# A change to a kernel

A Trainium2 kernel in raw Bass. Each change is traced through the code before it is run; then its result is given, and at the end why.

## The inputs

From the reference program:

~~~python
D_MODEL = 1024
BATCH = 1
SEQ = 256
DEPTH = 1
DEC_BATCH = 8
DEC_SEQ = 8
PAST_LEN = 2048
PAGE_SIZE = 128
N_META = 16
D_MIX = D_MODEL
C_A = D_MIX // 2
HEAD_A = 64
H_A = C_A // HEAD_A
C_B = D_MIX - C_A
CONV_W = 31
D_DECAY_LORA = 64
D_AAA_LORA = 64
D_GATE_LORA = 128
SHIFT_COLS = 3 * C_A + D_DECAY_LORA + D_AAA_LORA + D_GATE_LORA
IN_COLS = SHIFT_COLS + 2 * C_B
N_EXPERTS = 32
TOP_K = 4
D_FF = D_MODEL
SWIGLU_LIMIT = 7.0
SWIGLU_ALPHA = 1.702
MOE_BLOCK = 128
RMS_EPS = 1e-5
LN_EPS = 1e-5
GN_EPS = 64e-5
kernel_name = "rwkv7_conformer_conv_moe_hybrid_step"
~~~

The reference program's inputs, by name, type and shape:

~~~text
x_prompt: float32 [1, 256, 1024]
x_sample: float32 [8, 8, 1024]
state_wkv: float32 [1, 8, 8, 64, 64]
state_shift: float32 [1, 8, 1792]
state_conv: float32 [1, 8, 30, 512]
meta_tokens: float32 [16, 1024]
norm_mix: float32 [1, 1024]
w_in: float32 [1, 1024, 2816]
tshift_mu: float32 [1, 1792]
decay_w0: float32 [1, 512]
decay_w2: float32 [1, 64, 512]
iclr_a0: float32 [1, 512]
iclr_a2: float32 [1, 64, 512]
gate_g2: float32 [1, 128, 512]
k_k: float32 [1, 512]
k_a: float32 [1, 512]
r_k: float32 [1, 8, 64]
lnx_w: float32 [1, 512]
lnx_b: float32 [1, 512]
glu_b: float32 [1, 1024]
dw_weight: float32 [1, 31, 512]
dw_bias: float32 [1, 512]
conv_ln_w: float32 [1, 512]
conv_ln_b: float32 [1, 512]
w_out: float32 [1, 1024, 1024]
norm_ffn: float32 [1, 1024]
w_router: float32 [1, 1024, 32]
b_router: float32 [1, 32]
w_gate: float32 [1, 32, 1024, 1024]
b_gate: float32 [1, 32, 1024]
w_up: float32 [1, 32, 1024, 1024]
b_up: float32 [1, 32, 1024]
w_down: float32 [1, 32, 1024, 1024]
b_down: float32 [1, 32, 1024]
norm_final: float32 [1024]
~~~

## The kernel

This version passes the check below. Parts that the changes do not touch are left out, as marked.

~~~python
from contextlib import ExitStack
import concourse.bass as bass
from concourse import mybir
ALU = mybir.AluOpType
ACT = mybir.ActivationFunctionType
AX = mybir.AxisListType
F32 = mybir.dt.float32
BF16 = mybir.dt.bfloat16
I32 = mybir.dt.int32
U32 = mybir.dt.uint32
P = 128
DM = 1024
KC = DM // P
# ... lines 14 to 18 left out
TILES = [(0, 128), (128, 128), (256, NT - 256)]
# ... lines 20 to 35 left out
C = 64
# ... lines 37 to 44 left out
def build(nc, a):
    ctx = ExitStack()
    with ctx:
# ... lines 48 to 57 left out
        bank = ctx.enter_context(nc.psum_tensor("bank", [P, 8, 512], F32))
# ... lines 59 to 79 left out
        def b3(ap, n):
            return ap.unsqueeze(2).broadcast_to([ap.shape[0], ap.shape[1], n])
        def b2(ap, n):
            return ap.unsqueeze(1).broadcast_to([ap.shape[0], n, ap.shape[1]])
# ... lines 84 to 98 left out
        bias2 = take(2, DM, dt=BF16)
        cursor[0] = bias_at + 3 * CA
        expert_row = take(NE)
        gffn = take(KC)
# ... lines 103 to 131 left out
        def load_unit(sp, t):
# ... lines 133 to 138 left out
            else:
                u = OUT_ORDER[t - UNITS_IN]
                src = a["w_out"][0].rearrange("(c p) n -> p c n", p=P)[:, 2 * u:2 * u + 2, :]
                sp.dma_start(slot(t, DM), src).then_inc(unit_landed[slot_no(t)], 16)
# ... lines 143 to 153 left out
        xt = take(3, DM)
# ... lines 155 to 176 left out
        junk = [flat(v)[:, 0:DM] for v in (rT, kT, vT)]
# ... lines 178 to 206 left out
        a_index = {cb: i for i, cb in enumerate(cb for cb in order if cb < NBA)}
        at_block = {cb: n for n, cb in enumerate(order)}
# ... lines 209 to 217 left out
        def load_vectors(eng, first, last):
            for k in range(first, last):
# ... lines 220 to 225 left out
        with nc.Block() as block:
# ... lines 227 to 275 left out
            def _(act):
# ... lines 277 to 351 left out
                for t, (t0, n) in enumerate(TILES):
# ... lines 353 to 415 left out
            def _(pe):
                M = nc.tensor
                pe.wait_ge(R["consts_done"], 1)
                def idle_product(n):
                    for _ in range(n):
                        mm = M.matmul(bank[:, 6, 384:512], ones, ones, start=True, stop=True)
                    return mm
                idle_product(4)
                pe.wait_ge(R["g_in"], 16)
                M.transpose(bank[:, 7, 400:400 + KC], vrow[0:KC, 0, :], ident[0:KC, 0:KC]).then_inc(R["g_turned"], 1)
                idle_product(2)
                for i, (t0, n) in enumerate(TILES):
                    pe.wait_ge(x_in[i], 32 if i != 1 else 16)
                    for c in range(KC):
                        if i == 0 and c == KC - 1:
                            pe.wait_ge(R["g_copied"], 1)
                        mm = M.transpose(bank[:, c, t0:t0 + n], xt[0:n, i, P * c:P * c + P], ident[0:n, 0:n])
# ... lines 433 to 435 left out
                for i, (t0, n) in enumerate(TILES):
                    mm = M.matmul(bank[:, 7, t0:t0 + n], ones[0:n, :], rdiag[0:n, i, 0:n], start=True, stop=True)
                mm.then_inc(R["rbc_done"], 1)
                pe.wait_ge(R["xkeep_ready"], 2)
                idle_product(2).then_inc(R["idle_done"], 1)
# ... lines 441 to 479 left out
                for t, (t0, n) in enumerate(TILES):
                    M.matmul(bank[0:n, 4 + t, :], lor_tanh[:, t0:t0 + n], loraw[0:65, 0, :], start=True, stop=True)\
# ... lines 482 to 495 left out
                def cumulate(j):
                    for t, (t0, n) in enumerate(TILES):
                        w = 2 * (t // 2)
                        M.matmul(bank[:, 4 + 2 * (j % 2), t0:t0 + n], LDtok[0:n, t, P * j:P * j + P],
                                 cmask[0:n, w + 1, 0:n], start=True, stop=True)
                        mm = M.matmul(bank[:, 5 + 2 * (j % 2), t0:t0 + n], LDtok[0:n, t, P * j:P * j + P],
# ... lines 502 to 569 left out
            def _(dve):
# ... lines 571 to 582 left out
                for i, (t0, n) in enumerate(TILES):
# ... lines 584 to 591 left out
                V.tensor_scalar(small[:, 0:3], small[:, 8:11], 1.0 / DM, RMS_EPS, ALU.mult, ALU.add)\
# ... lines 593 to 595 left out
                V.tensor_tensor(rdiag, b2(ident, 3), b3(small[:, 12:15], P), ALU.mult).then_inc(R["rdiag_ready"], 1)
# ... lines 597 to 651 left out
                def conv_steps():
                    for k, (h, tap, r) in enumerate((h, tap, r) for h in range(2) for tap in range(CW) for r in range(2)):
# ... lines 654 to 810 left out
        S = {n: lsem("scan_" + n) for n in names}
        plan = [(l, p) for l in range(1, 6) for p in range(NP3) if l <= max(LAST[2 * p], LAST[2 * p + 1])]
        number = {x: k for k, x in enumerate(plan)}
        plan_t = [(l, p) for l, p in plan if l < max(LAST[2 * p], LAST[2 * p + 1])]
        number_t = {x: k for k, x in enumerate(plan_t)}
# ... lines 816 to 842 left out
        def scan_pool(pool):
# ... lines 844 to 857 left out
            s4 = seq4.unsqueeze(1).unsqueeze(3).broadcast_to([P, NPAIR, 4, HD])
            T.tensor_tensor(Kx, Ktok[2][:, 1].unsqueeze(2).broadcast_to([P, NPAIR, 4, HD]), s4, ALU.mult)
            T.tensor_tensor(Bx, Btok[2][:, 1].unsqueeze(2).broadcast_to([P, NPAIR, 4, HD]), s4, ALU.mult)\
                .then_inc(S["kx_ready"], 1)
            T.tensor_tensor(diagG, identc.unsqueeze(1).unsqueeze(1).broadcast_to([P, NPAIR, NSEQ, HD]),
                            eL[:, :, SM + SL - 1:NT:SL].unsqueeze(3).broadcast_to([P, NPAIR, NSEQ, HD]), ALU.mult)\
# ... lines 864 to 903 left out
        def scan_pe(pe):
            M = nc.tensor
            def turn(b, p, srcs):
                for q in range(2):
                    n = SZ[2 * p + q]
                    src, ts = srcs[q]
                    for j in range(NPAIR):
                        for i in range(2):
                            mm = M.matmul(bank2(b)[64 * i:64 * i + n, q, j, :], src[64 * i:64 * i + 64, j, ts:ts + n],
                                          ident[64 * i:64 * i + 64, 64 * i:64 * i + 64], start=True, stop=True)
                return mm
            M.transpose(bank[0:NBA * (1 + NSEQ), 7, 0:P], lastc[:, :], ident).then_inc(S["last_turned"], 1)
            for p in range(NP3):
                turn(3 + p, p, [(vT, CH[2 * p]), (vT, CH[2 * p + 1])]).then_inc(S["v_turned"], 1)
            for p in range(NP3):
# ... lines 919 to 923 left out
                turn(0, p, [(kT, CH[2 * p]), (Khat, 0) if p == 2 else (kT, CH[2 * p + 1])])\
                    .then_inc(S["kt_turned"], 1)
                turn(1, p, [(bT, CH[2 * p]), (Bhat, 0) if p == 2 else (bT, CH[2 * p + 1])])\
# ... lines 927 to 1026 left out
            def each(b, lhs, rhs, n_out, n_free, first, last):
                for j in range(NPAIR):
                    for i in range(2):
                        mm = M.matmul(bank1(b)[64 * i:64 * i + n_out, j, 0:n_free], lhs(i, j), rhs(i, j),
                                      start=(first and j == 0), stop=(last and j == NPAIR - 1))
# ... lines 1032 to 1114 left out
        def scan_dve(dve):
# ... lines 1116 to 1120 left out
            g_end = eL[:, :, SM + SL - 1:NT:SL].unsqueeze(3).broadcast_to([P, NPAIR, NSEQ, SL])
# ... lines 1122 to 1125 left out
            for p in range(NP3):
                for q in range(2):
                    w = int(2 * p + q == 5)
                    dve.wait_ge(S["sk_done"], 2 * p + q + 1)
                    V.tensor_tensor(MK[p][:, q], bankw(2 + q),
                                    msel[:, w].unsqueeze(1).broadcast_to([P, NPAIR, 2, C]), ALU.mult)\
# ... lines 1132 to 1162 left out
            for c in range(5):
# ... lines 1164 to 1170 left out
                g_end = eL[:, :, ts + n - 1:ts + n].broadcast_to([P, NPAIR, C])
# ... lines 1172 to 1178 left out
        h = at_word(0, 3, DM)
# ... lines 1180 to 1182 left out
        xT = at_word(3072, 4, 2, C)
# ... lines 1184 to 1187 left out
        xg = at_word(5504, 512)
# ... lines 1189 to 1195 left out
        fin = at_word(8000, 3, DM)
        acc = at_word(13440, 3, DM)
        xTk = at_word(13440, KC, NT)
        gfin = at_word(16512, DM)
# ... lines 1200 to 1204 left out
        lg4 = at_word(30336, NT)
        sq4 = at_word(30848, NT)
        ycg = at_word(31184, 4, NT)
        gT32 = at_word(31744, NT)
        Pm0 = at_word(32080, 3, C)
        Pg = at_word(32080, 3, 2, C)
        Pm = at_word(32528, 3, C)
        esel = at_word(32720, C, dt=BF16)
        rk = at_word(32752, 3)
        over = [7424]
        def bit(*shape, dt=F32):
            n = 1
            for d in shape:
                n *= d
            v = at_word(over[0], *shape, dt=dt)
            over[0] += (n + 1) // 2 if dt == BF16 else n
            assert over[0] <= 8000
            return v
        logits = bit(3, NE)
        best = bit(3, 8)
        left = bit(3, NE)
        top = bit(3, 8)
        ex = bit(3, NE)
        esum = bit(3)
        erec = bit(3)
        mask = bit(3, NE, dt=BF16)
        cnt, extra, incA, incB, exc = bit(NE), bit(NE), logits[:, 0, :], logits[:, 1, :], logits[:, 2, :]
        eps = small[:, 48:49]
        eps_fin = small[:, 49:50]
        F = {n: lsem("f_" + n) for n in [
            "x_in", "bias_raw", "wr_in", "gffn_in", "gfin_in", "bias_in",
            "ysum_done", "ysum_ready", "ymean_done", "y_centered", "y_squared", "yvar_done", "yroot_ready", "yinv_ready", "ybc_done",
# ... lines 1237 to 1243 stand in the diff
            "pgt_ready", "cmb_done", "cmb_read", "mstep", "pstep", "eps_set", "fin_sq", "fin_root", "fin_ready", "over_added"]}
        BIG = 2 * UNIT
        EU, NSLOT, GROUP = 6, 8, 4
        NGROUP = NE // GROUP
        PER = EU * GROUP
        landed = [lsem(f"big_landed{i}") for i in range(NSLOT)]
        last_landed = lsem("last_landed")
        extra_landed = lsem("extra_landed")
        second = [at_word(29824, 2, DM), at_word(0, 2, DM)]
        BIG_SLOT = [0, 1, 4, 5, 6, 2, 3, 7]
        FREED_BY = [0, 0, 0, 0, 0, UNITS_IN + 2, UNITS_IN + 4, UNITS_IN + 4]
        def counter(it, group=1, r=0):
            def at(m, c):
                return it * (group * m) + (r * m + c)
            return at
        def place(k, shift=1):
            return (k - shift) % NSLOT
        def unit_tile(s):
            s = BIG_SLOT[s]
            v = in_ring(BIG * s, BIG, 1)[:, :, 0] if s < 4 else at_word(EXT_AT[s - 4], BIG)
            return v.rearrange("p (c n) -> p c n", n=DM)
        def unit_src(e, n):
            w = a[("w_gate", "w_up", "w_down")[n // 2]][0][bass.ds(e, 1)]
            return w.rearrange("o (u p q) n -> u p (o q) n", u=2, q=4)[n % 2]
        def start_unit(sp, e, k, s):
            sp.dma_start(unit_tile(s), unit_src(e, k % EU)).then_inc(landed[s], 16)
        CMB_BANKS = [5, 4, 3, 2, 6, 7]
        ACC_BANKS = [[6, 7, 6], [0, 1, 2]]
        def out_rows(cc):
            t = UNITS_IN + OUT_ORDER.index(cc // 2)
            return slot(t, DM)[:, cc % 2, :]
        def project_z(pe, d, first=4, last=8):
            if d == 0 and first == 4:
# ... lines 1277 to 1281 left out
            for cc in range(first, last):
                mm = nc.tensor.matmul(bank[:, (d + 1) % 2, 0:NT], out_rows(cc)[:, P * d:P * d + P], zT[:, cc - 4, :],
                                      start=(cc == 4), stop=(cc == 7))
                if d == KC - 1 and cc == 5:
                    mm.then_inc(unit_used, 1)
            if last == 8:
                mm.then_inc(F["zp_done"], 1)
        def over_blocks(eng, body, after):
            n_over = eng.value_load(blocktab[0:1, NBLK:NBLK + 1], min_val=0, max_val=NOVER)
            with eng.If(n_over > 0):
                with eng.Fori(NE, NE + NOVER) as it:
                    with eng.If(n_over > it - NE):
                        body(it)
                after()
        fin_junk = at_word(8000 + 3 * DM, DM)
        with nc.Block() as block:
            @block.sync
            def _(sp):
                scan_sp(sp)
                sp.wait_ge(S["st_done"], 4)
                sp.wait_ge(S["e_ready"], len(plan))
                sp.dma_start(flat(xTk), xt_dram).then_inc(F["x_in"], 16)
                sp.wait_ge(S["w_done"], 5)
                sp.dma_start(wr, a["w_router"][0].rearrange("(c p) e -> p c e", c=KC)).then_inc(F["wr_in"], 16)
                sp.dma_start(brow, a["b_router"].broadcast_to([P, NE])).then_inc(F["wr_in"], 16)
                sp.dma_start(gffn2, a["norm_ffn"][0].rearrange("(c p) -> p c", c=KC),
                             allow_slow_non_contiguous=True).then_inc(F["wr_in"], 16)
                for u in range(2):
                    sp.dma_start(gffn.rearrange("p (q h) -> p h q", q=4)[:, u],
                                 a["norm_ffn"][0].rearrange("(u p q) -> u p q", u=2, q=4)[u],
                                 allow_slow_non_contiguous=True).then_inc(F["gffn_in"], 16)
                sp.wait_ge(F["zp_copied"], 1)
                sp.dma_start(a["wkv_prompt"][0, 0].rearrange("(j h) v k -> (h v) j k", h=2), zpT)\
                    .then_inc(out_stored, 16)
                for i, nm in enumerate(("b_gate", "b_up")):
# ... lines 1317 to 1324 stand in the diff
                for s in range(NSLOT):
                    k = s + 1 if s else 0
                    if s == 7:
                        sp.wait_ge(F["acc_turned"], 6)
                        for half in range(2):
                            sp.dma_start(second[half], unit_src(0, 1)[:, 2 * half:2 * half + 2, :])\
                                .then_inc(extra_landed, 16)
                    if s == 5:
                        sp.wait_ge(F["bias_split"], 1)
                        for b in range(3):
                            for q in range(4):
                                sp.dma_start(bias2[NE * b:NE * b + NE, :, 256 * q:256 * q + 256],
                                             bpart[b][NE * q:NE * q + NE, :, :]).then_inc(F["bias_in"], 16)
                    if FREED_BY[s]:
                        sp.wait_ge(unit_used, FREED_BY[s])
                    start_unit(sp, k // EU, k, s)
                sp.wait_ge(F["ssq_done"], 2)
                for q in range(4):
                    sp.dma_start(bdown[NE * q:NE * q + NE, :], a["b_down"][0][:, 512 * (q % 2):512 * (q % 2) + 512])\
                        .then_inc(F["bdown_in"], 16)
                for k in range(NSLOT + 1, PER):
                    sp.wait_ge(unit_used, UPRE + (k - NSLOT + 1 if k > NSLOT + 1 else 1))
                    start_unit(sp, k // EU, k, place(k))
                with sp.Fori(1, NGROUP - 1) as it:
                    for k in range(PER):
                        sp.wait_ge(unit_used, it * PER + (UPRE + k - NSLOT + 1))
                        start_unit(sp, it * GROUP + k // EU, k, place(k))
                for k in range(PER):
                    sp.wait_ge(unit_used, (NGROUP - 1) * PER + (UPRE + k - NSLOT + 1))
                    if k < PER - 1:
                        start_unit(sp, NE - GROUP + k // EU, k, place(k))
                    else:
                        for half, s in ((0, landed[place(k)]), (1, last_landed)):
# ... lines 1358 to 1363 stand in the diff
                    for n in range(EU):
                        start_unit(sp, e, n, n)
                sp.wait_ge(F["tab_ready"], 1)
                def again():
                    sp.wait_ge(F["fin_ready"], 6)
                over_blocks(sp, body, again)
                for i in range(3):
                    sp.wait_ge(F["fin_ready"], i + 1)
                    if i == 0:
                        sp.dma_start(a["y_prompt"][0, 0:P - META, :], fin[META:P, 0, :]).then_inc(out_stored, 16)
                    elif i == 1:
                        sp.dma_start(a["y_prompt"][0, P - META:2 * P - META, :], fin[:, 1, :])\
                            .then_inc(out_stored, 16)
                    else:
                        sp.dma_start(a["y_prompt"][0, 2 * P - META:SEQ, :], fin[0:META, 2, :])\
                            .then_inc(out_stored, 16)
                        sp.dma_start(a["y_sample"].rearrange("s t d -> (s t) d"), fin[META:META + NSA, 2, :])\
                            .then_inc(out_stored, 16)
                sp.wait_ge(out_stored, 16 * (stores[0] + 5 + 4))
            @block.gpsimd
            def _(pool):
                scan_pool(pool)
                T = nc.gpsimd
                pool.wait_ge(F["x_in"], 16)
                for d in range(KC):
                    pool.wait_ge(F["zp_ready"], d + 1)
                    T.tensor_tensor(x2T[:, d, :], x2T[:, d, :], xTk[:, d, :], ALU.add).then_inc(F["zx_ready"], 1)
                pool.wait_ge(F["yT_ready"], 4)
                pool.wait_ge(F["bias_raw"], 16 * 8)
                pstep = chain(pool, F["pstep"])
                pstep(T.tensor_copy(bpart[0], brq))
                pstep(T.tensor_tensor(brq, brq, bpart[0], ALU.subtract))
                pstep(T.tensor_copy(bpart[1], brq))
# ... lines 1397 to 1399 left out
            def _(act):
# ... lines 1401 to 1409 left out
                act.wait_ge(F["ysum_done"], 1)
                A.copy(yrstd, bank[:, 4, 0:NT]).then_inc(F["ysum_ready"], 1)
                take_z(1)
                for j in range(4):
                    act.wait_ge(F["y_centered"], j + 1)
                    A.activation(ysq[:, j, :], yT[:, j, :], ACT.Square).then_inc(F["y_squared"], 1)
                take_z(2)
                take_z(3)
                act.wait_ge(F["yvar_done"], 1)
                act.wait_ge(F["eps_set"], 1)
                A.activation(yrstd, bank[:, 2, 0:NT], ACT.Sqrt, bias=eps, scale=1.0 / HD)\
                    .then_inc(F["yroot_ready"], 1)
                for d in range(4, KC):
                    take_z(d)
                def take_acc(hb, i):
                    n = TILES[i][1]
                    act.wait_ge(F["acc_turned"], 3 * hb + i + 1)
                    A.copy(acc[0:n, i, 512 * hb:512 * hb + 512], bank[0:n, ACC_BANKS[hb][i], :])\
                        .then_inc(F["acc_ready"], 1)
                for d in range(KC):
                    act.wait_ge(F["x2_ready"], d + 1)
                    if d == 4:
                        act.wait_ge(F["ssq_done"], 1)
                    A.activation(xsq[:, d % 4, :], x2T[:, d, :], ACT.Square).then_inc(F["xsq_ready"], 1)
                    if d >= 5:
                        take_acc(0, d - 5)
                act.wait_ge(F["ssq_done"], 2)
                A.copy(sq4, bank[:, 5, 0:NT]).then_inc(F["sq4_ready"], 1)
                act.wait_ge(F["ms_ready"], 1)
                A.activation(small[:, 20:23], small[:, 16:19], ACT.Sqrt).then_inc(F["rms_ready"], 1)
                for i in range(3):
                    take_acc(1, i)
                def take_rows(n):
# ... lines 1443 to 1449 stand in the diff
                act.wait_ge(unit_used, UPRE + 2)
                for i, (t0, n) in enumerate(TILES):
                    A.activation(h[0:n, i, :], acc[0:n, i, :], ACT.Identity, scale=small[0:n, 28 + i:29 + i])\
                        .then_inc(F["h_ready"], 1)
                def sigmoid(at):
                    act.wait_ge(F["t1_ready"], at(1, 1))
                    A.activation(sg, t1, ACT.Sigmoid, scale=ALPHA).then_inc(F["sg_ready"], 1)
                def take_act(at):
                    act.wait_ge(F["a_turned"], at(1, 1))
                    A.copy(aT.rearrange("p m h s -> p (m h s)"), bank[:, 4, :]).then_inc(F["aT_ready"], 1)
                    act.wait_ge(F["pgt_done"], at(1, 1))
                    A.copy(PgT.rearrange("p i t -> p (i t)")[:, 0:NT], bank[:, 3, 0:NT]).then_inc(F["pgt_ready"], 1)
                def take_down(at):
                    act.wait_ge(unit_used, at(EU, UPRE + EU))
                    A.copy(ys, bank[:, 2, :]).then_inc(F["ys_ready"], 1)
# ... lines 1465 to 1471 stand in the diff
                        A.copy(gT32, bank[:, 6, 0:NT]).then_inc(F["gt_ready"], 1)
# ... lines 1473 to 1479 stand in the diff
                for r in range(GROUP):
                    body(counter(0, GROUP, r), first=(r == 0))
                with act.Fori(1, NGROUP - 1) as it:
                    for r in range(GROUP):
                        body(counter(it, GROUP, r))
                for r in range(GROUP):
                    body(counter(NGROUP - 1, GROUP, r), last=(r == GROUP - 1))
                act.wait_ge(F["eps_set"], 1)
                A.activation(small[:, 50:51], eps_fin, ACT.Sqrt)
                def norm(i):
                    n = TILES[i][1]
                    A.activation(fin_junk[0:n, :], acc[0:n, i, :], ACT.Square, accum_out=small[0:n, 40 + i:41 + i])\
                        .then_inc(F["fin_sq"], 1)
                def root(i, k):
                    n = TILES[i][1]
                    act.wait_ge(F["fin_sq"], k)
                    A.activation(small[0:n, 36 + i:37 + i], small[0:n, 40 + i:41 + i], ACT.Sqrt,
                                 bias=eps_fin[0:n, :], scale=1.0 / DM).then_inc(F["fin_root"], 1)
                for i in range(3):
                    act.wait_ge(F["cmb_read"], 6 * (NE - 1) + 2 * i + 2)
                    norm(i)
                    root(i, i + 1)
                act.wait_ge(F["tab_ready"], 1)
                def again():
                    act.wait_ge(F["over_added"], 1)
                    for i in range(3):
                        norm(i)
                        root(i, 4 + i)
                over_blocks(act, over_body, again)
            @block.tensor
            def _(pe):
                scan_pe(pe)
                M = nc.tensor
# ... lines 1513 to 1560 left out
                def turn_rows(hb):
                    for i, (t0, n) in enumerate(TILES):
                        if hb == 0 and i == 2:
                            pe.wait_ge(F["acc_ready"], 1)
                        for c in range(4):
                            mm = M.transpose(bank[0:n, ACC_BANKS[hb][i], c * P:c * P + P], x2T[:, 4 * hb + c, t0:t0 + n],
# ... lines 1567 to 1591 left out
                for i, (t0, n) in enumerate(TILES):
                    mm = M.matmul(bank[0:n, 6, NE * i:NE * i + NE], lg4[:, t0:t0 + n], expert_row,
# ... lines 1594 to 1596 left out
                for i, (t0, n) in enumerate(TILES):
                    mm = M.matmul(bank[0:n, 6, NE * 3 + i:NE * 3 + i + 1], sq4[:, t0:t0 + n], ones[:, 0:1],
                                  start=True, stop=True)
                mm.then_inc(F["ssum_done"], 1)
                turn_rows(1)
                def idle_product(n):
                    for hb in range(n):
                        M.matmul(bank[64 * (hb % 2):64 * (hb % 2) + 64, 4, :], ones[:, 0:C], acc[:, 0, 0:512],
                                 start=True, stop=True)
                pe.wait_ge(F["acc_ready"], 5)
                idle_product(2)
                pe.wait_ge(F["mask_ready"], 1)
                for i, (t0, n) in enumerate(TILES):
                    o = bank[:, 3, NE * i:NE * i + NE]
                    for k in range(i):
                        M.matmul(o, onesbf, mask[:, k, :], start=(k == 0), stop=False)
                    M.matmul(o, tribf[0:n, :], mask[0:n, i, :], start=(i == 0), stop=True)
                for i, (t0, n) in enumerate(TILES):
                    mm = M.matmul(bank[:, 3, NE * 3:NE * 4], onesbf[0:n, :], mask[0:n, i, :],
                                  start=(i == 0), stop=(i == 2))
                mm.then_inc(F["rank_done"], 1)
                idle_product(2)
                def gather(rows, sel):
                    for i, (t0, m) in enumerate(TILES):
                        for hb in range(2):
                            mm = M.matmul(bank[64 * hb:64 * hb + 64, 5, :], sel[0:m, i, :],
                                          rows[0:m, i, 512 * hb:512 * hb + 512], start=(i == 0), stop=(i == 2))
                    mm.then_inc(F["gat_done"], 1)
                def turn(src, b):
                    for m in range(4):
                        mm = M.transpose(bank[:, b, m * P:m * P + P], src.rearrange("t (p q) -> t q p", q=4)[:, m, :], ident)
                    return mm
                def product(at, k0, b, tokens, w3, over, final=False, first=False):
                    for u in range(2):
                        r, base, shift = over
                        k = EU * r + k0 + u
# ... lines 1633 to 1638 stand in the diff
                            pe.wait_ge(landed[0], 16)
                        else:
                            pe.wait_ge(landed[s], base + 16 * ((k - shift) // NSLOT + 1))
                        for c in range(4):
                            cc = 4 * u + c
                            w = second[c // 2][:, c % 2, :] if in_extra else unit_tile(s)[:, c, :]
                            if final and u == 1 and c == 2:
                                pe.wait_ge(last_landed, 16)
                            for hb in range(2):
                                mm = M.matmul(bank[64 * hb:64 * hb + 64, b, :], tokens(cc),
                                              w[:, 512 * hb:512 * hb + 512], start=(cc == 0),
                                              stop=(w3 == 2 and cc == KC - 1))
                        mm.then_inc(unit_used, 1)
                    if w3 == 0:
                        pe.wait_ge(F["esel_ready"], at(1, 1))
                    if w3 < 2:
                        for hb in range(2):
                            mm = M.matmul(bank[64 * hb:64 * hb + 64, b, :], esel[0:3 * NE, :],
                                          bias2[0:3 * NE, w3, 512 * hb:512 * hb + 512], start=False, stop=True)
                    return mm
                def next_rows(at):
                    pe.wait_ge(F["p_ready"], at(1, 1))
                    gather(h, Pm)
                def turn_act(at):
                    pe.wait_ge(F["act_ready"], at(1, 1))
                    turn(sw, 4).then_inc(F["a_turned"], 1)
                def turn_p(at):
                    pe.wait_ge(F["pg_ready"], at(1, 1))
                    for i, (t0, m) in enumerate(TILES):
# ... lines 1668 to 1674 stand in the diff
                def down(at, over, final=False):
                    pe.wait_ge(F["aT_ready"], at(1, 1))
                    product(at, 4, 2, lambda cc: aT[:, cc % 4, cc // 4, :], 2, over, final)
                def combine(at, biased=False):
                    pe.wait_ge(F["ys_ready"], at(1, 1))
                    pe.wait_ge(F["pgt_ready"], at(1, 1))
                    if biased:
                        pe.wait_ge(F["gt_ready"], 1)
                        pe.wait_ge(F["bdown_in"], 16 * 4)
                        for k, bk in enumerate(CMB_BANKS):
                            g, (t0, m) = k % 4, TILES[k // 2]
                            M.matmul(bank[0:m, bk, :], gT32[NE * g:NE * g + NE, t0:t0 + m], bdown[NE * g:NE * g + NE, :],
                                     start=True, stop=False)
                    for k, bk in enumerate(CMB_BANKS):
                        i, hb = k // 2, k % 2
                        t0, m = TILES[i]
                        M.matmul(bank[0:m, bk, :], PgT[64 * hb:64 * hb + 64, i, 0:m], ys[64 * hb:64 * hb + 64, :],
                                 start=not biased, stop=True).then_inc(F["cmb_done"], 1)
                def body(it, r, first=False, second=False, last=False):
                    at = counter(it, GROUP, r)
                    before = counter(it, GROUP, r - 1)
                    over = (r, it * (16 * PER // NSLOT), 1)
                    gate_up(at, over, first)
                    if not first:
                        if not second:
                            pe.wait_ge(F["cmb_read"], before(6, 0))
                        combine(before, biased=second)
                        pe.wait_ge(F["cmb_read"], before(6, 1))
                    if first:
                        pe.wait_ge(F["h_ready"], 3)
                    if not last:
                        next_rows(counter(it, GROUP, r + 1))
                    if not first:
                        pe.wait_ge(F["cmb_read"], before(6, 2))
                    turn_act(at)
                    if not first:
# ... lines 1711 to 1717 stand in the diff
                            g, i = k % 4, k // 2
                            t0, m = TILES[i]
                            mm = M.matmul(bank[NE * g:NE * g + NE, 6, t0:t0 + m], gates[0:m, i, :], ident[0:m, 0:m],
                                          start=True, stop=True)
                        mm.then_inc(F["gt_turned"], 1)
                    if not first:
                        pe.wait_ge(F["cmb_read"], before(6, 4))
                    down(at, over, final=last)
                def over_body(it):
                    at = counter(it)
# ... lines 1728 to 1734 stand in the diff
                    turn_p(at)
                    down(at, over)
# ... lines 1737 to 1747 stand in the diff
                with pe.Fori(1, NGROUP - 1) as it:
                    for r in range(GROUP):
                        body(it, r)
                for r in range(GROUP):
                    body(NGROUP - 1, r, last=(r == GROUP - 1))
                pe.wait_ge(F["cmb_read"], 6 * (NE - 1))
                combine(counter(NE - 1))
                pe.wait_ge(F["tab_ready"], 1)
                over_blocks(pe, over_body, lambda: None)
            @block.vector
            def _(dve):
                scan_dve(dve)
                V = nc.vector
                link = chain(dve, F["dstep"])
                dve.wait_ge(out_stored, 16 * stores[0])
                V.memset(eps, GN_EPS)
                V.memset(eps_fin, RMS_EPS).then_inc(F["eps_set"], 1)
                for j in range(4):
                    dve.wait_ge(F["ymean_done"], j + 1)
                    V.scalar_tensor_tensor(yT[:, j, :], bank[:, 4 + j, 0:NT], -1.0 / HD, yT[:, j, :],
                                           ALU.mult, ALU.add).then_inc(F["y_centered"], 1)
                for j in range(4):
                    dve.wait_ge(F["y_centered"], j + 1)
                    V.scalar_tensor_tensor(ycg[:, j, :], yT[:, j, :], vecA[:, V_LW + j:V_LW + j + 1], gT[:, j, :],
                                           ALU.mult, ALU.mult)
                for j in range(4):
                    last = V.scalar_tensor_tensor(bonT[:, j, :], bonT[:, j, :], vecA[:, V_LB + j:V_LB + j + 1],
                                                  gT[:, j, :], ALU.add, ALU.mult)
                link(last)
                dve.wait_ge(F["yroot_ready"], 1)
                V.reciprocal(yrstd, yrstd).then_inc(F["yinv_ready"], 1)
                dve.wait_ge(F["wr_in"], 48)
                V.tensor_tensor(wr, wr, b3(gffn2, NE), ALU.mult).then_inc(F["wrg_ready"], 1)
# ... lines 1781 to 1799 left out
                for i, n in ((0, P), (1, P), (2, TILES[2][1])):
                    last = V.tensor_scalar(small[0:n, 16 + i:17 + i], bank[0:n, 6, NE * 3 + i:NE * 3 + i + 1],
                                           1.0 / (32 * DM), RMS_EPS, ALU.mult, ALU.add)
                last.then_inc(F["ms_ready"], 1)
                dve.wait_ge(F["rms_ready"], 1)
                V.reciprocal(small[:, 28:31], small[:, 20:23]).then_inc(F["rstd_ready"], 1)
                dve.wait_ge(F["rstd_ready"], 1)
                dve.wait_ge(F["logits_done"], 1)
                for i in range(3):
                    last = V.scalar_tensor_tensor(logits[:, i, :], bank[:, 6, NE * i:NE * i + NE],
                                                  small[:, 28 + i:29 + i], brow, ALU.mult, ALU.add)
                link(last)
                for i in range(3):
                    last = V.max(out=best[:, i, :], in_=logits[:, i, :])
                link(last)
                link(V.tensor_copy(top[:, :, 0:TOPK], best[:, :, 0:TOPK]))
                for i in range(3):
                    last = V.match_replace(out=left[:, i, :], in_to_replace=top[:, i, :], in_values=logits[:, i, :],
                                           imm_value=-3.0e38)
                link(last)
                V.tensor_tensor(mask, left, logits, ALU.not_equal).then_inc(F["mask_ready"], 1)
                V.tensor_tensor(ex, logits, best[:, :, 0:1].broadcast_to([P, 3, NE]), ALU.subtract)\
                    .then_inc(F["top_ready"], 1)
                dve.wait_ge(F["rank_done"], 1)
                link(V.scalar_tensor_tensor(rankm, bank[:, 3, 0:3 * NE].rearrange("p (i e) -> p i e", e=NE), 1.0,
                                            mask, ALU.add, ALU.mult))
                for i, (t0, m) in enumerate(TILES):
                    last = V.tensor_scalar(Pm0[0:m, i, :], slot_iota[0:m, :], rankm[0:m, i, 0:1],
                                           small[0:m, 28 + i:29 + i], ALU.is_equal, ALU.mult)
                last.then_inc(F["p_ready"], 1)
                V.tensor_copy(cnt, bank[:, 3, NE * 3:NE * 4])
                V.memset(blockbase[:, 0:NE], 0.0)
                link(V.tensor_copy(blocktab[:, 0:NE], exp_iota))
                dve.wait_ge(F["gffn_in"], 32)
                dve.wait_ge(out_stored, 16 * (stores[0] + 5))
                def take_x(n):
                    dve.wait_ge(F["x_done"], n)
# ... lines 1837 to 1843 stand in the diff
                                                  scalar=0.0, op0=ALU.mult, op1=ALU.add,
                                                  accum_out=esum[:, i:i + 1])
                link(last)
                link(V.reciprocal(erec, esum))
                link(V.tensor_tensor(gates, ex, b3(erec, NE), ALU.mult))
                def make_p(col):
                    for i, (t0, m) in enumerate(TILES):
                        last = V.tensor_scalar(Pm[0:m, i, :], slot_iota[0:m, :], col(i, m), None, ALU.is_equal)
                    last.then_inc(F["p_ready"], 1)
                def make_pg(col, e):
                    for i, (t0, m) in enumerate(TILES):
                        last = V.tensor_scalar(Pg[0:m, i], b2(slot_iota[0:m, :], 2), col(i, m),
                                               gates[0:m, i, bass.ds(e, 1)], ALU.is_equal, ALU.mult)
                    last.then_inc(F["pg_ready"], 1)
                def make_esel(e):
                    V.tensor_scalar(esel[0:3 * NE, :], ones[0:3 * NE, 0:C], expert_row[0:3 * NE, bass.ds(e, 1)], None,
                                    ALU.mult).then_inc(F["esel_ready"], 1)
                def make_table():
                    link(V.tensor_scalar(extra, cnt, float(C), None, ALU.is_gt))
                    for b in range(2, -(-NT // C)):
                        link(V.scalar_tensor_tensor(extra, cnt, float(C * b), extra, ALU.is_gt, ALU.add))
                    link(V.tensor_copy(incA, extra))
                    src, dst = incA, incB
                    for d in (1, 2, 4, 8, 16):
                        V.tensor_copy(dst[:, 0:d], src[:, 0:d])
                        link(V.tensor_tensor(dst[:, d:NE], src[:, d:NE], src[:, 0:NE - d], ALU.add))
                        src, dst = dst, src
                    link(V.tensor_tensor(exc, src, extra, ALU.subtract))
                    pth = b3(exp_iota[:, 0:NOVER], NE)
                    found = sel3[:, 2 * NOVER:3 * NOVER, :]
                    link(V.tensor_tensor(found, b2(exc, NOVER), pth, ALU.is_le))
                    link(V.tensor_tensor(sel3[:, 0:NOVER, :], b2(src, NOVER), pth, ALU.is_gt))
                    link(V.tensor_tensor(found, found, sel3[:, 0:NOVER, :], ALU.mult))
# ... lines 1877 to 1899 left out
                def add_rows(at):
                    for i, (t0, m) in enumerate(TILES):
                        for hb in range(2):
                            k = 2 * i + hb
                            dve.wait_ge(F["cmb_done"], at(6, k + 1))
                            o = acc[0:m, i, 512 * hb:512 * hb + 512]
                            V.tensor_tensor(o, o, bank[0:m, CMB_BANKS[k], :], ALU.add).then_inc(F["cmb_read"], 1)
                def body(it, r, first=False, last=False):
# ... lines 1908 to 1911 left out
                    if first:
# ... lines 1913 to 1917 left out
                    if not first:
                        add_rows(counter(it, GROUP, r - 1))
                    if not last:
# ... lines 1921 to 1923 left out
                        take_x(at(1, 2))
                def over_body(it):
# ... lines 1926 to 1934 left out
                    take_x(at(1, 1))
                    glu(at, at(2, 2 - NE))
                    add_rows(at)
                body(0, 0, first=True)
# ... lines 1939 to 1946 left out
                dve.wait_ge(F["gfin_in"], 16)
                last_at = counter(NE - 1)
                def add_tile(i):
                    m = TILES[i][1]
                    for k in (2 * i, 2 * i + 1):
                        dve.wait_ge(F["cmb_done"], last_at(6, k + 1))
                        o = acc[0:m, i, 512 * (k % 2):512 * (k % 2) + 512]
                        V.tensor_tensor(o, o, bank[0:m, CMB_BANKS[k], :], ALU.add).then_inc(F["cmb_read"], 1)
                def scale(i, k):
                    n = TILES[i][1]
                    dve.wait_ge(F["fin_root"], k)
                    link(V.reciprocal(small[0:n, 44 + i:45 + i], small[0:n, 36 + i:37 + i]))
                    V.scalar_tensor_tensor(fin[0:n, i, :], acc[0:n, i, :], small[0:n, 44 + i:45 + i], gfin[0:n, :],
# ... lines 1960 to 1973 left out
_INS = ['x_prompt', 'x_sample', 'state_wkv', 'state_shift', 'state_conv', 'meta_tokens', 'norm_mix', 'w_in',
        'tshift_mu', 'decay_w0', 'decay_w2', 'iclr_a0', 'iclr_a2', 'gate_g2', 'k_k', 'k_a', 'r_k', 'lnx_w', 'lnx_b',
        'glu_b', 'dw_weight', 'dw_bias', 'conv_ln_w', 'conv_ln_b', 'w_out', 'norm_ffn', 'w_router', 'b_router',
        'w_gate', 'b_gate', 'w_up', 'b_up', 'w_down', 'b_down', 'norm_final']
_OUTS = [("y_prompt", (1, SEQ, DM)), ("y_sample", (NSEQ, SL, DM)), ("wkv_prompt", (1, 1, NH, HD, HD)),
# ... lines 1979 to 1995 left out
~~~

## The check

Each version is built for the chip and then run in the instruction-level simulator with its race detector on. The run must end, and the outputs must be finite and agree with the reference within bounds. A version can fail by a data race, a semaphore race, a deadlock, NaN or inf, wrong values, a read of memory that it has not written, or a refusal by the build. The simulator fills memory that was never written with NaN and refuses most reads of bytes that still belong to an earlier tile.

## Change 1, to the kernel above

~~~diff
--- before.py
+++ after.py
@@ -1237,7 +1237,7 @@
             "y_scaled", "yT_ready", "dstep",
             "zp_done", "zp_ready", "zx_ready", "xy_done", "x2_ready", "xsq_ready", "ssq_done", "lg_done", "lg4_ready", "sq4_ready",
             "acc_turned", "acc_ready", "ms_ready", "rms_ready", "wrg_ready", "ssum_done", "logits_done",
-            "rstd_ready", "h_ready", "gat_done", "xg_ready", "bdown_in", "gt_turned", "gt_ready",
+            "rstd_ready", "h_ready", "x0_done", "x0_ready", "gat_done", "xg_ready", "bdown_in", "gt_turned", "gt_ready",
             "zp_turned", "zp_copied", "top_ready", "ex_ready", "mask_ready", "rank_done", "tab_ready", "bias_split",
             "p_ready", "pg_ready", "esel_ready", "x_done", "x_ready", "g_done", "u_done",
             "t1_ready", "sg_ready", "act_ready", "a_turned", "aT_ready", "ys_ready", "pgt_done",
@@ -1317,8 +1317,6 @@
                     for q in range(4):
                         sp.dma_start(brq[NE * q:NE * q + NE, i, :], a[nm][0][:, 256 * q:256 * q + 256])\
                             .then_inc(F["bias_raw"], 16)
-                sp.dma_start(gfin, a["norm_final"].rearrange("(o d) -> o d", o=1).broadcast_to([P, DM]))\
-                    .then_inc(F["gfin_in"], 16)
                 sp.wait_ge(S["y_read"], 5)
                 sp.wait_ge(S["s_ready"], 5)
                 sp.wait_ge(S["zT_ready"], 4)
@@ -1358,6 +1356,8 @@
                             w = a["w_down"][0][NE - 1].rearrange("(u p q) n -> u p q n", u=2, q=4)[1]
                             sp.dma_start(unit_tile(place(k))[:, 2 * half:2 * half + 2, :], w[:, 2 * half:2 * half + 2, :])\
                                 .then_inc(s, 16)
+                sp.dma_start(gfin, a["norm_final"].rearrange("(o d) -> o d", o=1).broadcast_to([P, DM]))\
+                    .then_inc(F["gfin_in"], 16)
                 def body(it):
                     e = sp.value_load(blocktab[0:1, bass.ds(it, 1)], min_val=0, max_val=NE - 1)
                     sp.wait_ge(unit_used, it * EU + UPRE)
@@ -1443,7 +1443,6 @@
                     act.wait_ge(F["gat_done"], n)
                     A.copy(xg, bank[:, 5, :]).then_inc(F["xg_ready"], 1)
                 act.wait_ge(F["bias_split"], 1)
-                take_rows(1)
                 act.wait_ge(F["top_ready"], 1)
                 A.activation(ex, ex, ACT.Exp).then_inc(F["ex_ready"], 1)
                 act.wait_ge(out_stored, 16 * (stores[0] + 5))
@@ -1465,7 +1464,7 @@
                 def body(at, first=False, last=False):
                     sigmoid(at)
                     if not last:
-                        take_rows(at(1, 2))
+                        take_rows(at(1, 1))
                     take_act(at)
                     if first:
                         act.wait_ge(F["gt_turned"], 1)
@@ -1473,7 +1472,7 @@
                     take_down(at)
                 def over_body(it):
                     at = counter(it)
-                    take_rows(at(1, 1))
+                    take_rows(at(1, 0))
                     sigmoid(at)
                     take_act(at)
                     take_down(at)
@@ -1633,6 +1632,7 @@
                         s = place(k, shift)
                         in_extra = first and k == 1
                         if in_extra:
+                            pe.wait_ge(F["x_ready"], 1)
                             pe.wait_ge(extra_landed, 32)
                         elif first and k == 0:
                             s = 0
@@ -1668,7 +1668,7 @@
                         mm = M.transpose(bank[:, 3, i * P:i * P + m], Pg[0:m, i, :, :], ident[0:m, 0:m])
                     mm.then_inc(F["pgt_done"], 1)
                 def gate_up(at, over, first=False):
-                    pe.wait_ge(F["x_ready"], at(1, 1))
+                    pe.wait_ge(F["x0_ready"] if first else F["x_ready"], at(1, 1))
                     product(at, 0, 0, lambda cc: xT[:, cc % 4, cc // 4, :], 0, over, first=first)\
                         .then_inc(F["g_done"], 1)
                     product(at, 2, 1, lambda cc: xT[:, cc % 4, cc // 4, :], 1, over).then_inc(F["u_done"], 1)
@@ -1711,7 +1711,7 @@
                         pe.wait_ge(F["cmb_read"], before(6, 3))
                     turn_p(at)
                     if not last:
-                        pe.wait_ge(F["xg_ready"], at(1, 2))
+                        pe.wait_ge(F["xg_ready"], at(1, 1))
                         turn(xg, 5).then_inc(F["x_done"], 1)
                     if first:
                         for k in range(6):
@@ -1728,7 +1728,7 @@
                     over = (0, it * 16 + 16 * (PER * NGROUP // NSLOT - NE), 0)
                     pe.wait_ge(F["cmb_read"], at(6, 0))
                     next_rows(at)
-                    pe.wait_ge(F["xg_ready"], at(1, 1))
+                    pe.wait_ge(F["xg_ready"], at(1, 0))
                     turn(xg, 5).then_inc(F["x_done"], 1)
                     gate_up(at, over)
                     turn_act(at)
@@ -1737,11 +1737,13 @@
                     combine(at)
                 pe.wait_ge(F["p_ready"], 1)
                 pe.wait_ge(F["acc_ready"], 6)
-                gather(acc, Pm0)
-                idle_product(1)
-                pe.wait_ge(F["xg_ready"], 1)
-                turn(xg, 5).then_inc(F["x_done"], 1)
-                idle_product(2)
+                for u in range(2):
+                    for q in range(4):
+                        for i, (t0, m) in enumerate(TILES):
+                            mm = M.matmul(bank[:, 5 - u, P * q + C * u:P * q + C * u + C],
+                                          acc[0:m, i, 512 * u:512 * u + 512].rearrange("t (p q) -> t q p", q=4)[:, q, :],
+                                          Pm0[0:m, i, :], start=(i == 0), stop=(i == 2))
+                    mm.then_inc(F["x_done"] if u else F["x0_done"], 1)
                 pe.wait_ge(F["bias_in"], 16 * 12)
                 for r in range(GROUP):
                     body(0, r, first=(r == 0), second=(r == 1))
@@ -1837,7 +1839,11 @@
                     V.tensor_tensor(xT, bank[:, 5, :].rearrange("p (m h s) -> p m h s", h=2, s=C),
                                     gffn.rearrange("p (m h) -> p m h", h=2).unsqueeze(3).broadcast_to([P, 4, 2, C]),
                                     ALU.mult).then_inc(F["x_ready"], 1)
-                take_x(1)
+                for u in range(2):
+                    dve.wait_ge(F["x_done"] if u else F["x0_done"], 1)
+                    V.tensor_tensor(xT[:, :, u, :], bank[:, 5 - u, :].rearrange("p (m h s) -> p m h s", h=2, s=C)[:, :, u, :],
+                                    b3(gffn.rearrange("p (m h) -> p m h", h=2)[:, :, u], C), ALU.mult)\
+                        .then_inc(F["x_ready"] if u else F["x0_ready"], 1)
                 dve.wait_ge(F["ex_ready"], 1)
                 for i in range(3):
                     last = V.tensor_tensor_reduce(out=ex[:, i, :], in0=ex[:, i, :], in1=mask[:, i, :], scale=1.0,
~~~

### Trace

1. The hunks in order.
- Names: semaphores `x0_done` and `x0_ready` added to `F`.
- SP: the `gfin` DMA (words 16512 to 17536, `gfin_in`) moves from before the first units to after the last weight stream.
- ACT: `take_rows(1)` goes. `take_rows` counts drop by one in `body` and `over_body` (`gat_done`, `xg_ready`).
- PE `product`: a wait on `x_ready` 1 for `in_extra`.
- PE `gate_up`: the first trip waits on `x0_ready`.
- PE `body` and `over_body`: `xg_ready` counts drop by one.
- PE prologue: gather, xg turn and idle products are replaced by 24 matmuls of `acc` and `Pm0` into banks 5 and 4, with `x0_done` and `x_done`.
- DVE: `take_x(1)` becomes two half writes of `xT`.

2. Does the new product give the old layout? Before, gather put slot s of half hb on partition 64hb+s, and `turn` with "t (p q) -> t q p" gave bank 5 column 128m+64h+s on partition p = x[s, 512h+4p+m]. Now lhsT is `acc[0:m, i, 512u:512u+512]` viewed the same way at q: K=m, M=128, step 4. The rhs `Pm0[0:m, i, :]` has N=64. The output column is 128q+64u+s, and partition p holds x[s, 512u+4p+q]. DVE reads "(m h s)" at h=u, which is exactly the written columns. For u=0, q=3 these are 384 to 447; for u=1, q=3 they are 448 to 511. No unwritten column is read. The scale rstd is inside `Pm0`, as before.

3. Accumulation flags. Per q, start is at i=0 and stop at i=2, and groups in a bank run one after another. The Trainium skill (PSUM page) says a first matmul clears written bits over the whole bank but not data. A finished q=0 therefore survives q=1's start, and no group is open across another's start. The sum is right.

4. Operands: fp32 SBUF inputs from partition 0, K up to 128, output 64 fp32 columns within one bank. DVE: `xT[:, :, u, :]` is [P,4,C], the bank view is [P,4,C], and `b3` of a [P,4] view of `gffn` is [P,4,C]. Only one input is PSUM. These are legal shapes. `gffn[(m h)]` at h=u is the same factor as the old broadcast.

5. Are banks 5 and 4 free at the start? PE waits `acc_ready` 6. ACT issues the `sq4` copy out of bank 5 before the three `take_acc(1, i)`, and it increments `sq4_ready`; the PE lines that consume sq4 are partly left out, but ACT is a strict FIFO and acc 4 to 6 follow the copy. Bank 4 is already written by `idle_product` earlier on PE, so its reader had to be finished by then. PE to PE writes from one row tile are in order, and here the operands of `idle_product` and of the new matmuls all start at partition 0.

6. Bank reuse afterwards. Next writer of bank 5: `next_rows` in body 0, after `gate_up`, which waited `x0_ready` 1; DVE has finished reading bank 5. Next writer of bank 4: `turn_act`, after PE passed `x_ready` 1 at k=1. While PE fills bank 4, DVE reads bank 5: different banks.

7. Could the first gate product read half of `xT` too soon? `product` with k0=0: u=0 is k=0, cc 0..3, reading `xT[:, cc, 0, :]`, covered by `x0_ready`. u=1 is k=1, `in_extra` true, so `pe.wait_ge(F["x_ready"], 1)` comes before cc 4..7, reading h=1. DVE writes h=1 while PE reads h=0: the bytes interleave but are disjoint (offsets 128m+64.. against 128m..). The up product comes later on PE. Closed for exact byte tracking.

8. Counts. `gat_done`: body e (0..30) gathers once, reaching e+1; ACT waits `at(1,1)`=e+1. e=0: 1; e=15: 16; e=30: 31. Body 31 has none. Over block it=32: the gather makes 32 and ACT waits `at(1,0)`=32. `xg_ready` is the same: PE waits 1, 16, 31, then 32.
`x_done`: 1 from the prologue, then e+2 in body e; DVE waits `at(1,2)`: 2, 17, 32. Over: 33 against `at(1,1)`=33. `x_ready`: body e waits e+1, and the u=1 write supplies 1. `x0_ready`: `at(1,1)`=1 at r=0. All agree.
Left-out DVE lines 1908 to 1934 might name `gat_done`; they are not shown.

9. Reads of `Pm0` against `Pg` and `Pm`. `Pg` shares word 32080. DVE writes it only after the half writes, hence after `x_done`, which the last u=1 matmul raises; the Trainium skill (TensorE page) says matmuls finish in program order, so the u=0 reads are done as well. `acc` is next changed by `add_rows` after `cmb_done`, later on PE.

10. What went with the removed `take_rows(1)`? The chain `bias_split` -> ACT -> `xg_ready` -> `x_done` -> DVE's first write of `xT` at 3072 to 3584. Does `xT` share bytes with `brq` or `bpart`? Their placement is left out. The DMAs reading `bpart` were not ordered before that write in the passing version either, since `bias_split` precedes them; only `brq` could matter. `act.wait_ge(F["bias_split"], 1)` itself stays, so the first `xg` write remains guarded. PE still waits `bias_in` 16*12 before body 0. DVE keeps its `out_stored` and `gffn_in` waits before writing `xT`. Nothing printed puts `brq` on these words.

11. First xg write: now in body 0 after `sigmoid`, waiting `gat_done` 1. PE gathers after `h_ready` 3; ACT wrote `h` before `body`, needing `unit_used` UPRE+2, which PE reaches in the first gate product without needing `xg`. No cycle. Later, xg is overwritten at `gat_done` e+1, a gather that follows PE's read of the previous turn.

12. `gfin` late. The last stream wait is (NGROUP-1)*PER+UPRE+16, reached inside the last group; DVE needs `gfin_in` only after the bodies, so it cannot hold back PE. Before, words 16512 to 17536 stayed live from the early load until `scale`, so no other buffer lay there meanwhile. `acc` ends at 16512. `gfin_in` still gets 16 once.

13. Two more semaphores against the 256 on the core, of which some are reserved: the total, and how `lsem` gives them, cannot be formed from the printed lines.

14. Weighing: layout, flags, bank handover and every printed count hold. The riskiest new access is PE reading h=0 of `xT` while DVE writes h=1, closed by the `x_ready` wait before k=1 and disjoint bytes. What remains is the unseen placement of `brq`, a possible hidden `gat_done` wait, and the semaphore total. The version is expected to pass.

Verdict before the run: it passes the check (chance of passing: 80 in 100).

### Result

The version passed the check.

## Why change 1 passed

A near version failed with a data race:

~~~text
PsumBankConflict: PSUM bank conflict (core 0): DVE READ(bank) and the earlier PE WRITE(bank) both use PSUM bank 5, partitions 0-31, and nothing orders them: the earlier instruction is PE instruction #1908 and engine DVE is only synchronized with PE instructions through #1898.
Prior Instruction I-3838 :  PE Matmult out=[dt.float32@bank_set+3008:[[4096, 128], [1, 64]]] in=[dt.float32@arena_set+35411:[[36800, 128], [1, 64]], dt.float32@arena_set+17286:[[36800, 128], [4, 128]]] start_tensor_calc=True stop_tensor_calc=False tile_size=(128, 128) tile_position=(0, 0) 
[cut]
~~~

From that version to this one:

~~~diff
--- before.py
+++ after.py
@@ -1741,5 +1741,5 @@
                     for q in range(4):
                         for i, (t0, m) in enumerate(TILES):
-                            mm = M.matmul(bank[:, 5, P * q + C * u:P * q + C * u + C],
+                            mm = M.matmul(bank[:, 5 - u, P * q + C * u:P * q + C * u + C],
                                           acc[0:m, i, 512 * u:512 * u + 512].rearrange("t (p q) -> t q p", q=4)[:, q, :],
                                           Pm0[0:m, i, :], start=(i == 0), stop=(i == 2))
@@ -1842,5 +1842,5 @@
                 for u in range(2):
                     dve.wait_ge(F["x_done"] if u else F["x0_done"], 1)
-                    V.tensor_tensor(xT[:, :, u, :], bank[:, 5, :].rearrange("p (m h s) -> p m h s", h=2, s=C)[:, :, u, :],
+                    V.tensor_tensor(xT[:, :, u, :], bank[:, 5 - u, :].rearrange("p (m h s) -> p m h s", h=2, s=C)[:, :, u, :],
                                     b3(gffn.rearrange("p (m h) -> p m h", h=2)[:, :, u], C), ALU.mult)\
                         .then_inc(F["x_ready"] if u else F["x0_ready"], 1)
~~~

The weakest point is the handover between the two halves. DVE starts reading after `x0_done`, while PE is still issuing the twelve u=1 matmuls. `bank[:, 5 - u, ...]` keeps them apart: PE writes bank 4 while DVE reads bank 5.

The near version put both halves in bank 5. In its message, `bank_set+3008` is 5·512 + 448, so column 128·3 + 64. With start True and stop False this is u=1, q=3, i=0, the tenth matmul of the second half. DVE was synchronized through #1898, and #1908 is ten later, so #1898 is the matmul that carries `x0_done`. The columns read (h=0) and written (h=1) are disjoint, yet the checker counts the bank and partitions. The PSUM page states the same rule for the chip: two engines in one bank and quadrant collide even at disjoint columns.

The other handovers hold. `x_done` covers DVE's read of bank 4, `x0_ready` precedes PE's next write of bank 5, and `pe.wait_ge(F["x_ready"], 1)` precedes both the h=1 operand reads and `turn(sw, 4)`.

The trace in hindsight. The forecast was right. Step 6 decided it: "while PE fills bank 4, DVE reads bank 5: different banks", with both later writers tied to `x0_ready` and `x_ready`. Steps 7 and 8 close the half read of `xT` and the shifted counts; 24 matmuls, 1/16/31 and 32 for `xg_ready`, and 2/17/32 and 33 for `x_done` all recount. Step 5 inferred from earlier idle products that bank 4 was free. Steps 8, 10 and 13 left open a hidden `gat_done` wait, the placement of `brq` and the semaphore total; the pass shows that none of them trips the build or the simulator, and a chip was not run.

To carry over. When one product is split so that a reader starts on the first half while TensorE still writes the second, check that the halves lie in different PSUM banks: disjoint columns of one bank and quadrant still conflict, in the checker and by the PSUM page.
